# Attention stage: evacuation of the weighed sums, joining of their two partition halves, and spreading of the per-head loads

A Trainium2 kernel in raw Bass, reviewed for correctness before it was run.

## The reference

~~~python
import jax, jax.numpy as jnp
from jax import lax
import numpy as np
D_MODEL = 1024
BATCH = 1
SEQ = 2048
DEPTH = 2
CHUNK = 64
N_MIXERS = 2
N_ATTN_LAYERS = (DEPTH + 1) // 2
N_RNN_LAYERS = DEPTH // 2
ATTN_HEADS = 16
ATTN_HEAD_DIM = D_MODEL // ATTN_HEADS
ATTN_WIDTH = ATTN_HEADS * ATTN_HEAD_DIM
Q_BLOCK = 128
RNN_WIDTH = D_MODEL
RNN_BLOCK_WIDTH = 256
RNN_BLOCKS = RNN_WIDTH // RNN_BLOCK_WIDTH
CONV_WIDTH = 4
LRU_C = 8.0
DEEPNORM_ALPHA = (2.0 * DEPTH) ** 0.25
DEEPNORM_BETA = (8.0 * DEPTH) ** -0.25
LN_EPS = 1e-5
kernel_name = "fox_rglru_deepnorm_hybrid"
def layer_norm(x, g, b):
    xf = x.astype(jnp.float32)
    mu = jnp.mean(xf, axis=-1, keepdims=True)
    var = jnp.mean(jnp.square(xf - mu), axis=-1, keepdims=True)
    y = (xf - mu) * lax.rsqrt(var + LN_EPS) * g.astype(jnp.float32) + b.astype(jnp.float32)
    return y.astype(x.dtype)
def forgetting_attention(x, w_in, b_f, w_out):
    B, S, _ = x.shape
    H, Dh = ATTN_HEADS, ATTN_HEAD_DIM
    proj = jnp.einsum("bsd,de->bse", x, w_in)
    q, k, v, gate = jnp.split(proj[..., :4 * ATTN_WIDTH], 4, axis=-1)
    f_logit = proj[..., 4 * ATTN_WIDTH:].astype(jnp.float32) + b_f.astype(jnp.float32)
    cum = jnp.cumsum(jax.nn.log_sigmoid(f_logit), axis=1).transpose(0, 2, 1)
    def heads(t):
        return t.reshape(B, S, H, Dh).transpose(0, 2, 1, 3)
    q = heads(q) * (Dh ** -0.5)
    k = heads(k)
    v = heads(v)
    outs = []
    for blk in range(S // Q_BLOCK):
        q0 = blk * Q_BLOCK
        q1 = q0 + Q_BLOCK
        s = jnp.einsum("bhqd,bhkd->bhqk", q[:, :, q0:q1], k[:, :, :q1]).astype(jnp.float32)
        s = s + cum[:, :, q0:q1, None] - cum[:, :, None, :q1]
        causal = (q0 + jnp.arange(Q_BLOCK))[:, None] >= jnp.arange(q1)[None, :]
        p = jax.nn.softmax(jnp.where(causal, s, -jnp.inf), axis=-1)
        outs.append(jnp.einsum("bhqk,bhkd->bhqd", p.astype(v.dtype), v[:, :, :q1]))
    o = jnp.concatenate(outs, axis=2).transpose(0, 2, 1, 3).reshape(B, S, ATTN_WIDTH)
    return jnp.einsum("bse,ed->bsd", o * jax.nn.silu(gate), w_out)
def rglru_block(x, w_in, conv_w, conv_b, w_a, b_a, w_i, b_i, lam, w_out):
    B, S, _ = x.shape
    proj = jnp.einsum("bsd,de->bse", x, w_in)
    u, gate = jnp.split(proj, 2, axis=-1)
    u_pad = jnp.pad(u, ((0, 0), (CONV_WIDTH - 1, 0), (0, 0)))
    u = conv_b + sum(u_pad[:, tap:tap + S] * conv_w[tap] for tap in range(CONV_WIDTH))
    ub = u.reshape(B, S, RNN_BLOCKS, RNN_BLOCK_WIDTH)
    r = jax.nn.sigmoid(jnp.einsum("bsnc,ncd->bsnd", ub, w_a).reshape(B, S, RNN_WIDTH) + b_a)
    i = jax.nn.sigmoid(jnp.einsum("bsnc,ncd->bsnd", ub, w_i).reshape(B, S, RNN_WIDTH) + b_i)
    log_a = -LRU_C * r.astype(jnp.float32) * jax.nn.softplus(-lam.astype(jnp.float32))
    a = jnp.exp(log_a)
    bterm = jnp.sqrt(-jnp.expm1(2.0 * log_a)) * (i * u).astype(jnp.float32)
    def combine(left, right):
        a1, b1 = left
        a2, b2 = right
        return a1 * a2, a2 * b1 + b2
    _, h = lax.associative_scan(combine, (a, bterm), axis=1)
    y = h.astype(x.dtype) * jax.nn.silu(gate)
    return jnp.einsum("bse,ed->bsd", y, w_out)
def setup_inputs(seed: int = 0) -> dict:
    key = jax.random.key(seed)
    ks = jax.random.split(key, 16)
    nA, nR = N_ATTN_LAYERS, N_RNN_LAYERS
    f32 = jnp.float32
    x = jax.random.normal(ks[0], (BATCH, SEQ, D_MODEL), f32)
    ln_g = 1.0 + 0.02 * jax.random.normal(ks[1], (DEPTH, D_MODEL), f32)
    ln_b = 0.02 * jax.random.normal(ks[2], (DEPTH, D_MODEL), f32)
    attn_w_in = jax.random.normal(ks[3], (nA, D_MODEL, 4 * ATTN_WIDTH + ATTN_HEADS), f32) * D_MODEL ** -0.5
    attn_b_f = jax.random.uniform(ks[4], (nA, ATTN_HEADS), f32, 1.0, 4.0)
    attn_w_out = jax.random.normal(ks[5], (nA, ATTN_WIDTH, D_MODEL), f32) * (ATTN_WIDTH ** -0.5 * DEEPNORM_BETA)
    rnn_w_in = jax.random.normal(ks[6], (nR, D_MODEL, 2 * RNN_WIDTH), f32) * D_MODEL ** -0.5
    rnn_conv_w = jax.random.normal(ks[7], (nR, CONV_WIDTH, RNN_WIDTH), f32) * CONV_WIDTH ** -0.5
    rnn_conv_b = 0.02 * jax.random.normal(ks[8], (nR, RNN_WIDTH), f32)
    rnn_w_a = jax.random.normal(ks[9], (nR, RNN_BLOCKS, RNN_BLOCK_WIDTH, RNN_BLOCK_WIDTH), f32) * RNN_BLOCK_WIDTH ** -0.5
    rnn_b_a = 0.02 * jax.random.normal(ks[10], (nR, RNN_WIDTH), f32)
    rnn_w_i = jax.random.normal(ks[11], (nR, RNN_BLOCKS, RNN_BLOCK_WIDTH, RNN_BLOCK_WIDTH), f32) * RNN_BLOCK_WIDTH ** -0.5
    rnn_b_i = 0.02 * jax.random.normal(ks[12], (nR, RNN_WIDTH), f32)
    a0 = jax.random.uniform(ks[13], (nR, RNN_WIDTH), f32, 0.9, 0.999)
    rnn_lambda = jnp.log(a0) - jnp.log1p(-a0)
    rnn_w_out = jax.random.normal(ks[14], (nR, RNN_WIDTH, D_MODEL), f32) * (RNN_WIDTH ** -0.5 * DEEPNORM_BETA)
    return {
        "x": x, "ln_g": ln_g, "ln_b": ln_b,
        "attn_w_in": attn_w_in, "attn_b_f": attn_b_f, "attn_w_out": attn_w_out,
        "rnn_w_in": rnn_w_in, "rnn_conv_w": rnn_conv_w, "rnn_conv_b": rnn_conv_b,
        "rnn_w_a": rnn_w_a, "rnn_b_a": rnn_b_a, "rnn_w_i": rnn_w_i, "rnn_b_i": rnn_b_i,
        "rnn_lambda": rnn_lambda, "rnn_w_out": rnn_w_out,
    }
def reference(x, ln_g, ln_b, attn_w_in, attn_b_f, attn_w_out, rnn_w_in, rnn_conv_w,
              rnn_conv_b, rnn_w_a, rnn_b_a, rnn_w_i, rnn_b_i, rnn_lambda, rnn_w_out):
    for layer in range(DEPTH):
        idx = layer // N_MIXERS
        if layer % N_MIXERS == 0:
            h = forgetting_attention(x, attn_w_in[idx], attn_b_f[idx], attn_w_out[idx])
        else:
            h = rglru_block(x, rnn_w_in[idx], rnn_conv_w[idx], rnn_conv_b[idx],
                            rnn_w_a[idx], rnn_b_a[idx], rnn_w_i[idx], rnn_b_i[idx],
                            rnn_lambda[idx], rnn_w_out[idx])
        x = layer_norm(DEEPNORM_ALPHA * x + h, ln_g[layer], ln_b[layer])
    return x
_drawn_inputs = setup_inputs
def setup_inputs(seed=0):
    import zlib
    import numpy as np
    out = dict(_drawn_inputs(seed))
    spreads = {}
    factors = {'rnn_conv_b': 5.87, 'rnn_b_a': 64.0, 'rnn_b_i': 55.859}
    for name, (base, spread) in spreads.items():
        noise = np.random.default_rng([zlib.crc32(name.encode()), seed]).standard_normal(out[name].shape)
        drawn = base * np.exp(spread * noise) if base else spread * noise
        out[name] = __import__('jax').numpy.asarray(drawn.astype(out[name].dtype))
    for name, factor in factors.items():
        out[name] = (out[name] * factor).astype(out[name].dtype)
    return out
~~~

## The kernel before

This version passed the check below.

Parts that the change does not touch are left out, as marked.

~~~python
import itertools
from contextlib import ExitStack
import concourse.bass as bass
from concourse import mybir
P = 128
BANK = 512
ALU = mybir.AluOpType
ACT = mybir.ActivationFunctionType
F32 = mybir.dt.float32
F32R = mybir.dt.float32r
BF16 = mybir.dt.bfloat16
AX_X = mybir.AxisListType.X
HEADS = 16
HEAD_DIM = 64
CONV_WIDTH = 4
LRU_C = 8.0
LN_EPS = 1e-5
ALPHA = (2.0 * 2) ** 0.25
STRIP = 256
MASKED = 1e30
class Alloc:
    def __init__(self, nc, ctx, stage):
        self.nc, self.ctx, self.stage = nc, ctx, stage
    def sb(self, name, shape, dt=F32):
        return self.ctx.enter_context(self.nc.sbuf_tensor(f"{self.stage}_{name}", shape, dt))
    def ps(self, name, shape, dt=F32):
        return self.ctx.enter_context(self.nc.psum_tensor(f"{self.stage}_{name}", shape, dt))
    def sem(self, name):
        return self.nc.alloc_semaphore(f"{self.stage}_{name}")
def raw(ap):
    return ap.bitcast(F32)
HELD = {}
def project(nc, stage, x, w, groups, gate_bias=None, cum=None):
# ... lines 34 to 37 left out
    ident = HELD["ident"] = HELD["memory"].enter_context(nc.sbuf_tensor("ident", [P, P], F32))
    S, D = x.shape
    KC = D // P
    ST = S // P
    NS = S // BANK
    MT = STRIP // P
    TILES = MT * NS
    RING = 4
    EARLY = 2 * TILES
    WARM = 6
    w_v = w.rearrange("(c p) f -> p c f", p=P)
    strips = [(kind, col + j * STRIP, j, dst, g) for g, (kind, col, n, dst) in enumerate(groups) for j in range(n)]
    LAST = len(strips)
    FS = [kind for kind, *_ in strips].index("rows")
    WIDE = STRIP + HEADS
    SOFT = (FS + 1) * TILES + RING
# ... lines 54 to 67 left out
    with ExitStack() as ctx:
# ... lines 69 to 117 left out
        def sync(sp, behind):
# ... lines 119 to 171 left out
            for strip in range(2, LAST):
                if strip + 1 < LAST:
                    load_strip(strip + 1)
                for q in range(TILES):
                    store(strip * TILES + q)
                    if strip == LAST - 1:
                        behind(q)
        def gpsimd(pool):
            nc.gpsimd.memset(ident[:, :], 0.0).then_inc(ident_ready, 1)
            pool.wait_ge(ident_ready, 1)
            nc.gpsimd.affine_select(out=ident[:, :], in_=ident[:, :], compare_op=ALU.not_equal, fill=1.0, base=0,
                                    pattern=[[-1, P]], channel_multiplier=1).then_inc(ident_ready, 1)
            first = (slice(None), slice(None), slice(0, P))
            pool.wait_ge(w_loaded[0], 16)
            nc.gpsimd.tensor_copy(wh[0][first], wst[first]).then_inc(w_first, 1)
            pool.wait_ge(w_first, 1)
            nc.gpsimd.tensor_tensor(wl[0][first], wst[first], raw(wh[0][first]), ALU.subtract).then_inc(w_first, 1)
            for n in range(NS):
                pool.wait_ge(f_dve, 6 * n + 7)
# ... lines 191 to 282 left out
        def scalar(act):
            def high(t):
                for b in range(2):
                    act.wait_ge(x_turned, 2 * t + b + 1)
                    nc.scalar.activation(xh[:, 4 * b:4 * b + 4, t * P:(t + 1) * P], tps[(2 * t + b) % 4][:, :, :],
                                         ACT.Copy).then_inc(high_out, 1)
            def evacuate(t):
                kind, _, _, _, g = strips[place(t)[0]]
# ... lines 291 to 296 left out
                if place(t)[0] == FS:
# ... lines 298 to 300 left out
                    nc.scalar.activation(out[:, 0], heads(wide(t, 0)), ACT.Copy)
                    nc.scalar.activation(out[:, 1], heads(wide(t, 1)), ACT.Copy).then_inc(evac_h, 1)
                    return
                nc.scalar.activation(out, source(kind, s), func, scale=scale).then_inc(evac_h, 1)
# ... lines 305 to 334 left out
        def vector(dve, behind):
# ... lines 336 to 352 left out
            def take_low(t):
# ... lines 354 to 364 left out
                if scale != 1.0:
                    nc.vector.scalar_tensor_tensor(out=lo, in0=source(kind, s), scalar=scale, in1=raw(hi),
                                                   op0=ALU.mult, op1=ALU.subtract).then_inc(evac_l, 1)
                else:
                    nc.vector.tensor_tensor(lo, source(kind, s), raw(hi), ALU.subtract).then_inc(evac_l, 1)
# ... lines 370 to 375 left out
            def forget_sums(n):
# ... lines 377 to 383 left out
                dve.wait_ge(f_dve, 6 * n + 3)
                nc.vector.tensor_tensor_scan(fcum, fe, fo, last[:, 0:1], ALU.add, ALU.add).then_inc(f_scan, 1)
                dve.wait_ge(f_scan, n + 1)
                nc.vector.tensor_copy(f_out[n][0].bitcast(F32R), fcum).then_inc(f_dve, 1)
                nc.vector.tensor_scalar(f_out[n][2].bitcast(F32R), fcum, -1.0, None, ALU.mult).then_inc(f_dve, 1)
                dve.wait_ge(f_dve, 6 * n + 5)
                nc.vector.tensor_tensor(f_out[n][1], fcum, f_out[n][0], ALU.subtract).then_inc(f_dve, 1)
                dve.wait_ge(f_dve, 6 * n + 6)
                nc.vector.tensor_scalar(f_out[n][3], f_out[n][1], -1.0, None, ALU.mult).then_inc(f_dve, 1)
            for t in range(4):
                low(t)
# ... lines 395 to 417 left out
        HELD["project"] = {
            "programs": (sync, gpsimd, tensor, scalar, vector), "last": LAST - 1,
            "products": lambda e: e.wait_ge(products, LAST * TILES),
            "out": lambda e: e.wait_ge(evac_h, LAST * TILES),
            "strip": lambda e, strip: e.wait_ge(products, tile_done(strip)),
            "weights": lambda e: e.wait_ge(w_split, piece(LAST - 1)),
            "stored": lambda e, strips: [e.wait_ge(stored[s], 16 * strips * TILES // RING) for s in range(RING)],
            "forget": lambda e: (e.wait_ge(f_stored, 64 * NS), e.wait_ge(f_prod, NS)),
            "summed": lambda e: (e.wait_ge(f_dve, 6 * NS + 1), e.wait_ge(f_scan, NS)),
        }
def wait(engine, sem, value):
    if not isinstance(value, int) or value > 0:
        engine.wait_ge(sem, value)
def attend(nc, stage, qs, ks, vs, gs, cum, ys):
    pa, ident = HELD.pop("project"), HELD["ident"]
    pa_sync, pa_gpsimd, pa_tensor, pa_scalar, pa_vector = pa["programs"]
    S = qs.shape[2]
    D = qs.shape[1]
    QT = S // P
    GT = QT // 2
    GW = 2 * P
    STEPS = 2 * QT
    GROUPS = 2 * GT
    PAIRS = D // HEAD_DIM // 2
    PB = BANK // P
    TENSOR_ROWS = ("VTTVTVTSVVVT", "S", "STTVVTVVVVTVTTVVTV", "SV", "STVVVVVVTVSVVVVTVVV", "SVVVVVS", "SVTS",
                   "STVTS", "STVVSTVSTV", "STSVTTSV", "SVSTTS", "SVVTSVSTVV", "SVSTVSTVVVSV", "STTSSTVVVVTSVT",
                   "STVSVTSVTVVST", "SVVTSVVVVSS")
    VECTOR_ROWS = ("LXLLLL", "XLLL", "XLLLL", "X", "XLX", "XLX", "XLX", "XLX", "XLXLXLL", "XXLXL", "XXLX", "XLXXL",
                   "XLXXLLX", "XLLXLXLXL", "XLXLXLXL", "XXLLXLX")
    n_chunks = [(s % QT) // PB + 1 for s in range(STEPS)]
    first = [sum(n_chunks[:s]) for s in range(STEPS)]
    CH = sum(n_chunks)
    ROWS = 4
    TURN_LAG = 3
    SKIP = 3
    SB, TB = 2, 4
    HG = GT // 2
    LAG = 4
    AR = LAG + 2
    ALL = GROUPS * PAIRS
    assert CH % SB == 0 and CH % TB == 0 and GROUPS % 4 == 0
    def chunks_before(it, s):
        return it * CH + first[s] if s >= 0 else it * CH - CH + first[s + STEPS]
    def width(s, j):
        return min(BANK, (s % QT + 1) * P - j * BANK)
    with ExitStack() as ctx:
        a = Alloc(nc, ctx, stage)
        q1, q2, k1, k2, val, probs, ph, pl = ({} for _ in range(8))
        def rows(t, name, k, dt=F32R):
            t[k] = a.sb(f"{name}{k}", [P, S], dt)
        def values(k):
            val[k] = a.sb(f"val{k}", [P, QT, P], F32R)
        def turned_rows(t, name, k):
            t[k] = a.sb(f"{name}{k}", [P, QT, GW], F32R)
        rows(q1, "q1_", 0)
# ... lines 474 to 482 left out
        values(1)
        rows(probs, "probs", 1, F32)
        rows(k2, "k2_", 0)
        values(0)
        turned_rows(ph, "ph", 1)
        turned_rows(pl, "pl", 1)
        for k in range(2, ROWS):
            rows(probs, "probs", k, F32)
        gate = a.sb("gate", [HEAD_DIM, 4, GW])
        low_sum = a.sb("low_sum", [HEAD_DIM, 2, GW])
        scale = a.sb("scale", [HEAD_DIM, 2, HG, GW])
        att = a.sb("att", [HEAD_DIM, AR, GW])
        y = a.sb("y", [HEAD_DIM, GW])
        yh = a.sb("yh", [HEAD_DIM, 2, GW], F32R)
        yl = a.sb("yl", [HEAD_DIM, 2, GW], F32R)
        rden_rows = a.sb("rden_rows", [2 * HG, 2, P])
        a.sb("free", [P, 5 * P])
        mask = a.sb("mask", [P, BANK])
        least = a.sb("least", [P, ROWS, PB])
        den = a.sb("den", [P, 2, 2 * HG])
        rden = a.sb("rden", [P, 2, 2 * HG])
        sps = [a.ps(f"sps{i}", [P, BANK]) for i in range(SB)]
        tps = [a.ps(f"tps{i}", [P, PB, P]) for i in range(TB)]
        ops = [a.ps(f"ops{i}", [P, 2, GW]) for i in range(2)]
        inverse_sums = nc.dram_tensor("inverse_sums", (2, HG * GW), F32, kind="Internal").ap()
        def result(n):
            if n < ALL - LAG:
                return yh[:, n % 2, :], yl[:, n % 2, :]
            return scale[:, n // HG % 2, n % HG, :].bitcast(F32R), gate[:, n % 4, :].bitcast(F32R)
        waited = a.sem("waited")
        const_ready = a.sem("const_ready")
        ones_ready = [a.sem(f"ones_ready{i}") for i in range(2)]
# ... lines 515 to 524 left out
        high_out = a.sem("high_out")
        low_out = a.sem("low_out")
        weighed = a.sem("weighed")
        rden_ready = a.sem("rden_ready")
        rden_turned = a.sem("rden_turned")
        rden_out = a.sem("rden_out")
        rden_stored = a.sem("rden_stored")
        scale_loaded = [a.sem(f"scale_loaded{i}") for i in range(2)]
        moved = a.sem("moved")
        summed = a.sem("summed")
        scaled = a.sem("scaled")
        gated = a.sem("gated")
        y_ready = a.sem("y_ready")
        def sync(sp, behind):
            def head_rows(h):
                return slice(h * HEAD_DIM, (h + 1) * HEAD_DIM) if isinstance(h, int) else bass.ds(h * HEAD_DIM, HEAD_DIM)
            def load_first_head(q):
                lo, hi, A = slice(0, HEAD_DIM), slice(HEAD_DIM, P), HEAD_DIM
                if q == 0:
# ... lines 544 to 547 left out
                for c in range(q, q + 1):
# ... lines 549 to 551 left out
                                     (q2[0][lo, at], qs[1, lo, at]), (k2[0][lo, at], ks[0, lo, at])):
                        sp.dma_start(raw(dst), src).then_inc(first_rows[c], 16)
                    if c == 0:
                        sp.wait_ge(ones_ready[0], 2)
                    for dst, k in ((q2[0][A + 2:A + 4, at], 2), (k2[0][A:A + 2, at], 0)):
                        sp.dma_start(raw(dst), cum[k:k + 2, 0:1, at].rearrange("k h s -> (k h) s"))\
                            .then_inc(first_rows[c], 16)
                    sp.dma_start(raw(val[0][:, c * PB:(c + 1) * PB, :]),
                                 vs[at, 0:1, :].rearrange("(t p) h e -> p t (h e)", p=P)).then_inc(first_val[c], 16)
            def load_head(it, hp):
                h = 2 * it + hp
                rows = head_rows(h)
                one = bass.ds(h, 1) if not isinstance(h, int) else slice(h, h + 1)
                wait(sp, scored, chunks_before(it, QT * (hp + 1)) - CH if hp == 0 else it * CH)
                wait(sp, weighed, it * GROUPS - GT if hp == 0 else it * GROUPS)
                sp.sem_inc(waited, 1)
                lo, hi = slice(0, HEAD_DIM), slice(HEAD_DIM, P)
                A = HEAD_DIM
                for n, (dst, src) in enumerate(((q1[hp][lo, :], qs[0, rows, :]), (q1[hp][hi, :], qs[0, rows, :]),
                                 (k1[hp][lo, :], ks[0, rows, :]), (k1[hp][hi, :], ks[1, rows, :]),
                                 (q2[hp][lo, :], qs[1, rows, :]), (k2[hp][lo, :], ks[0, rows, :]),
                                 (q2[hp][A + 2:A + 4, :], cum[2:4, one, :].rearrange("k h s -> (k h) s")),
                                 (k2[hp][A:A + 2, :], cum[0:2, one, :].rearrange("k h s -> (k h) s")))):
                    if n == 6 and hp and isinstance(it, int) and it == 0:
                        sp.wait_ge(ones_ready[1], 2)
                    sp.dma_start(raw(dst), src).then_inc(head_loaded[hp], 16)
                sp.dma_start(raw(val[hp][:, :, :]), vs[:, one, :].rearrange("(t p) h e -> p t (h e)", p=P))\
                    .then_inc(val_loaded[hp], 16)
            def load_gate(n):
                h, c = n // GT, n % GT * GW
                wait(sp, gated, 2 * (n - 3))
                sp.dma_start(gate[:, n % 4, :], gs[head_rows(h), c:c + GW]).then_inc(gate_loaded[n % 4], 16)
            def store_rden(f):
                sp.wait_ge(rden_out, f + 1)
                sp.dma_start(inverse_sums[f % 2].rearrange("(e p) -> e p", p=P), rden_rows[:, f % 2, :])\
                    .then_inc(rden_stored, 16)
            def load_scale(f):
                wait(sp, gated, 2 * HG * (f - 1))
                sp.wait_ge(rden_stored, 16 * (f + 1))
                sp.dma_start(scale[:, f % 2, :, :].rearrange("p g s -> p (g s)"),
                             inverse_sums[f % 2].partition_broadcast(HEAD_DIM)).then_inc(scale_loaded[f % 2], 16)
            def store_y(n):
                h, c = n // GT, n % GT * GW
                sp.wait_ge(y_ready, n + 1)
                for l, t in enumerate(result(n)):
                    sp.dma_start(ys[l, head_rows(h), c:c + GW], raw(t)).then_inc(y_stored[n % 2], 16)
            pa_sync(sp, lambda q: load_first_head(q) if q < S // BANK else None)
            pa["products"](sp)
            load_gate(0)
            load_gate(1)
            load_head(0, 1)
            pa["stored"](sp, pa["last"] + 1)
            for n in range(ALL):
                if n + 2 < ALL - LAG + 2:
                    load_gate(n + 2)
                if n == 0:
                    store_rden(0)
                    load_scale(0)
                if n % HG == HG - 2 and n + 2 < ALL:
                    store_rden(n // HG + 1)
                if n % HG == HG - 1 and n + 1 < ALL:
                    load_scale(n // HG + 1)
                store_y(n)
                if n == ALL - LAG - 1:
                    for m in range(ALL - LAG + 2, ALL):
                        load_gate(m)
                behind(n)
                ahead = n + LAG + 1
                if ahead % GROUPS == 0 and ahead < ALL:
                    load_head(ahead // GROUPS, 1)
                if ahead % GROUPS == GT and ahead // GROUPS + 1 < PAIRS:
                    load_head(ahead // GROUPS + 1, 0)
        def gpsimd(pool):
            pa_gpsimd(pool)
            pa["summed"](pool)
            pa["stored"](pool, 12)
            nc.gpsimd.memset(mask[:, :], 0.0).then_inc(const_ready, 1)
            pool.wait_ge(const_ready, 1)
            nc.gpsimd.affine_select(out=mask[:, BANK - P:], in_=mask[:, BANK - P:], compare_op=ALU.is_ge, fill=MASKED,
                                    base=0, pattern=[[-1, P]], channel_multiplier=1).then_inc(const_ready, 1)
            pa["products"](pool)
            pool.wait_ge(const_ready, 2)
            nc.gpsimd.memset(raw(q2[1][HEAD_DIM:HEAD_DIM + 4, :]), 1.0).then_inc(ones_ready[1], 1)
            pool.wait_ge(ones_ready[1], 1)
            nc.gpsimd.memset(raw(k2[1][HEAD_DIM:HEAD_DIM + 4, :]), 1.0).then_inc(ones_ready[1], 1)
            pool.wait_ge(ones_ready[1], 2)
            pa["stored"](pool, pa["last"] + 1)
            def add_halves(n):
                pool.wait_ge(moved, 2 * n + 2)
                nc.gpsimd.tensor_tensor(att[:, n % AR, :], att[:, n % AR, :], low_sum[:, n % 2, :], ALU.add)\
                    .then_inc(summed, 1)
            def finish(n):
                b, f = n % 2, n // HG
                pool.wait_ge(gate_loaded[n % 4], 16 * (n // 4 + 1))
                pool.wait_ge(scale_loaded[f % 2], 16 * (f // 2 + 1))
                nc.gpsimd.tensor_tensor(gate[:, n % 4, :], scale[:, f % 2, n % HG, :], gate[:, n % 4, :], ALU.mult)\
                    .then_inc(scaled, 1)
                wait(pool, y_stored[b], 32 * (n // 2))
                wait(pool, scaled, n + 1)
                wait(pool, summed, n + 1)
                wait(pool, y_ready, n)
                nc.gpsimd.tensor_tensor(yh[:, b, :], att[:, n % AR, :], gate[:, n % 4, :], ALU.mult).then_inc(gated, 1)
                nc.gpsimd.tensor_tensor(y[:, :], att[:, n % AR, :], gate[:, n % 4, :], ALU.mult).then_inc(gated, 1)
                wait(pool, gated, 2 * n + 2)
                nc.gpsimd.tensor_tensor(yl[:, b, :], y[:, :], raw(yh[:, b, :]), ALU.subtract).then_inc(y_ready, 1)
            for n in range(ALL):
                add_halves(n)
                if n >= LAG:
                    finish(n - LAG)
        def tensor(pe):
            pa_tensor(pe)
            def score(it, s, j):
# ... lines 664 to 667 left out
                elif i == 0 and j == 0:
                    wait(pe, head_loaded[hp], 128 * (it + hp))
                c = first[s] + j
                w = width(s, j)
                out = sps[c % SB][:, 0:w]
                wait(pe, scores_out, it * CH + c - SB + 1)
                keys = slice(j * BANK, j * BANK + w)
                K = HEAD_DIM + 4
                nc.tensor.matmul(out, q1[hp][:, i * P:(i + 1) * P], k1[hp][:, keys], start=True, stop=False)
                nc.tensor.matmul(out, q2[hp][0:K, i * P:(i + 1) * P], k2[hp][0:K, keys], start=False, stop=True)\
                    .then_inc(scored, 1)
            def turn(it, s, j):
                if j == 0:
                    wait(pe, probs_ready, it * STEPS + s + 1)
                c = first[s] + j
                wait(pe, low_out, it * CH + c - TB + 1)
                if it == 0 and c == 0:
                    pa["out"](pe)
# ... lines 686 to 689 left out
            def weigh(it, g, lo, hi):
                hp, gh, b = g // GT, g % GT, g % 2
                KT = 2 * gh + 2
                if lo == 0:
                    if isinstance(it, int) and it == 0 and hp == 0:
                        if gh % 2 == 0:
                            pe.wait_ge(first_val[gh // 2], 16)
                    elif gh == 0:
                        wait(pe, val_loaded[hp], 16 * (it + hp))
                    wait(pe, low_out, it * CH + first[2 * g + 1] + n_chunks[2 * g + 1])
                    wait(pe, moved, 2 * (it * GROUPS + g - 1))
                    if g % HG == 0:
                        wait(pe, rden_out, (it * GROUPS + g) // HG)
                for kt in range(lo, hi):
                    c0 = P if kt == KT - 1 else 0
                    for t in (ph, pl):
                        mm = nc.tensor.matmul(ops[b][:, 0, c0:GW], val[hp][:, kt, :], t[b][:, kt, c0:GW],
                                              start=(kt == 0 and t is ph), stop=(kt == KT - 1 and t is pl))
                if hi == KT:
                    mm.then_inc(weighed, 1)
                    if g % HG == HG - 2:
                        f = (it * GROUPS + g) // HG
                        wait(pe, rden_ready, f + 1)
                        nc.tensor.transpose(ops[b][0:2 * HG, 1, 0:P], rden[:, f % 2, :], ident[:, :]).then_inc(rden_turned, 1)
            def chunk_stream():
                for it in range(PAIRS):
# ... lines 716 to 750 left out
        def scalar(act, beside):
            pa_scalar(act)
            pa["products"](act)
            def exps(it, s):
                i, g = s % QT, s // 2
                w = (i + 1) * P
                wait(act, scores_out, it * CH + first[s] + n_chunks[s])
                f = (it * GROUPS + g) // HG
                wait(act, rden_ready, f - 1)
                nc.scalar.activation(probs[s % ROWS][:, 0:w], probs[s % ROWS][:, 0:w], ACT.Exp,
                                     bias=least[:, s % ROWS, n_chunks[s] - 1:n_chunks[s]], scale=-1.0,
                                     accum_out=den[:, f % 2, s % (2 * HG):s % (2 * HG) + 1]).then_inc(probs_ready, 1)
            def high(it, s, j):
                i, g = s % QT, s // 2
                if j == 0:
                    wait(act, weighed, it * GROUPS + g - 1)
                c, n = first[s] + j, width(s, j) // P
                wait(act, turned, it * CH + c + 1)
                nc.scalar.activation(ph[g % 2][:, j * PB:j * PB + n, i % 2 * P:(i % 2 + 1) * P],
                                     tps[c % TB][:, 0:n, :], ACT.Copy).then_inc(high_out, 1)
            def move(it, g):
                n, b = it * GROUPS + g, g % 2
                act.wait_ge(weighed, n + 1)
                if n == 0:
                    pa["stored"](act, pa["last"] + 1)
                if n % HG == HG - 2:
                    f = n // HG
                    act.wait_ge(rden_turned, f + 1)
                    wait(act, rden_stored, 16 * (f - 1))
                    nc.scalar.activation(rden_rows[:, f % 2, :], ops[b][0:2 * HG, 1, 0:P], ACT.Copy).then_inc(rden_out, 1)
                wait(act, summed, n - 1)
                wait(act, gated, 2 * (n - AR + 1))
                nc.scalar.activation(att[:, n % AR, :], ops[b][0:HEAD_DIM, 0, :], ACT.Copy).then_inc(moved, 1)
                nc.scalar.activation(low_sum[:, b, :], ops[b][HEAD_DIM:P, 0, :], ACT.Copy).then_inc(moved, 1)
            def step(it, s, begun):
                def at(d, run):
                    n = s - d
                    if n >= 0 and n < STEPS:
                        run(it, n)
                    elif n < 0 and begun:
                        run(it - 1, n + STEPS)
                at(TURN_LAG, lambda t, n: [high(t, n, j) for j in range(n_chunks[n])])
                at(1, exps)
# ... lines 794 to 804 left out
        def vector(dve, beside):
            def ones(strip):
                if strip == pa["last"] - 1:
                    pa["forget"](dve)
                    pa["strip"](dve, strip)
                    for t in (q2[0], k2[0]):
                        nc.vector.memset(raw(t[HEAD_DIM:HEAD_DIM + 4, :]), 1.0).then_inc(ones_ready[0], 1)
            pa_vector(dve, ones)
            pa["products"](dve)
            dve.wait_ge(const_ready, 2)
            def take(it, s, j):
                if j == 0:
                    wait(dve, turned, chunks_before(it, s - ROWS + 1))
                c, w = first[s] + j, width(s, j)
                wait(dve, scored, it * CH + c + 1)
                if j:
                    wait(dve, scores_out, it * CH + c)
                out, scores, found = probs[s % ROWS][:, j * BANK:j * BANK + w], sps[c % SB][:, 0:w], least[:, s % ROWS, j:j + 1]
                before = least[:, s % ROWS, j - 1:j] if j else None
                if j + 1 == n_chunks[s]:
                    nc.vector.tensor_tensor_reduce(out, scores, mask[:, BANK - w:], 1.0, before if j else 3 * MASKED,
                                                   ALU.add, ALU.min, found).then_inc(scores_out, 1)
                else:
                    nc.vector.tensor_scalar(out, scores, 1.0, before, ALU.mult, ALU.min, accum_out=found)\
                        .then_inc(scores_out, 1)
            def low(it, s, j):
                i, g = s % QT, s // 2
                c, n = first[s] + j, width(s, j) // P
                wait(dve, high_out, it * CH + c + 1)
                at = (slice(None), slice(j * PB, j * PB + n), slice(i % 2 * P, (i % 2 + 1) * P))
                nc.vector.tensor_tensor(pl[g % 2][at], tps[c % TB][:, 0:n, :], raw(ph[g % 2][at]), ALU.subtract)\
# ... lines 836 to 849 left out
            def finish(n):
                f = n // HG
                dve.wait_ge(y_ready, n)
                dve.wait_ge(gate_loaded[n % 4], 16 * (n // 4 + 1))
                dve.wait_ge(scale_loaded[f % 2], 16 * (f // 2 + 1))
                nc.vector.tensor_tensor(gate[:, n % 4, :], scale[:, f % 2, n % HG, :], gate[:, n % 4, :], ALU.mult)\
                    .then_inc(scaled, 1)
                dve.wait_ge(scaled, n + 1)
                dve.wait_ge(summed, n + 1)
                high_, low_ = result(n)
                nc.vector.tensor_tensor(high_, att[:, n % AR, :], gate[:, n % 4, :], ALU.mult).then_inc(gated, 1)
                nc.vector.tensor_tensor(y[:, :], att[:, n % AR, :], gate[:, n % 4, :], ALU.mult).then_inc(gated, 1)
                dve.wait_ge(gated, 2 * n + 2)
                nc.vector.tensor_tensor(low_, y[:, :], raw(high_), ALU.subtract).then_inc(y_ready, 1)
            def step(it, s, begun):
                def at(d, run):
                    n = s - d
                    if n >= 0 and n < STEPS:
                        run(it, n)
                    elif n < 0 and begun:
                        run(it - 1, n + STEPS)
# ... lines 871 to 893 left out
                finish(n)
        HELD["attend"] = {
            "programs": (sync, gpsimd, tensor, scalar, vector),
            "scored": lambda e: e.wait_ge(scored, (PAIRS - 1) * CH + first[QT]),
            "last_scored": lambda e: e.wait_ge(scored, PAIRS * CH),
            "weighed": lambda e, n: e.wait_ge(weighed, n),
            "turned": lambda e: e.wait_ge(turned, PAIRS * CH),
            "scores_out": lambda e: e.wait_ge(scores_out, PAIRS * CH),
            "low_out": lambda e: e.wait_ge(low_out, PAIRS * CH),
            "moved": lambda e: (e.wait_ge(moved, 2 * ALL), e.wait_ge(rden_out, ALL // HG)),
            "stored": lambda e, n: [e.wait_ge(y_stored[b], 32 * ((n - b) // 2 + 1)) for b in range(2)],
            "groups": ALL, "half": GT,
        }
def merge(nc, stage, ys, w_out, x, ln_g, ln_b, out):
    HELD["merge"] = (ys, w_out, x, ln_g, ln_b)
def recur(nc, stage, us, gs, conv_w, conv_b, w_a, b_a, w_i, b_i, lam, w_out, x1, ln_g, ln_b, out):
    w_in = HELD.pop("w_in")
    ys0, w_out0, x0, ln_g0, ln_b0 = HELD.pop("merge")
    at, ident = HELD.pop("attend"), HELD["ident"]
    at_sync, at_gpsimd, at_tensor, at_scalar, at_vector = at["programs"]
    GROUPS = at["groups"]
    S, D = x1.shape
    ys1 = nc.dram_tensor("y_gated", (2, D, S), F32, kind="Internal").ap()
    KC, ST = D // P, S // P
    NC = S // BANK
    BLOCKS = w_a.shape[0]
    CT = 2
    STEPS = BLOCKS * NC
    STRIPS = 4 * BLOCKS
    TILES = STRIPS * NC
    RING = 4
    HALO = CONV_WIDTH - 1
    NPAR = CONV_WIDTH + 4
    KT = D // P
    EARLY = 2 * NC
    LATE = TILES - 2 * NC
    DH = D // BANK
    YW = 2 * P
    WP = 4
    CP = KC // WP
    KEPT = ST // 2
# ... lines 935 to 972 left out
    with ExitStack() as ctx:
# ... lines 974 to 1093 left out
        def _(sp):
# ... lines 1095 to 1150 left out
            def load_gate(n):
                wait(sp, y_split, 2 * n)
                stored_through(sp, tile_of(n // NC * 4 + 3, n % NC))
                sp.dma_start(gate[:, :, :], g_v[:, features(n), positions(n)]).then_inc(g_loaded, 16)
            def store_y(n):
                for k, y in enumerate((yh, yl)):
# ... lines 1157 to 1297 left out
        def _(pool):
            def scale_rows(r, n):
                m = ST * r + n
                pool.wait_ge(normed, m + 1)
                nc.gpsimd.tensor_tensor(residual(r, n), residual(r, n), gain[:, :], ALU.mult).then_inc(gained, 1)
                pool.wait_ge(gained, m + 1)
                nc.gpsimd.tensor_tensor(residual(r, n), residual(r, n), shift[:, :], ALU.add).then_inc(shifted, 1)
            at_gpsimd(pool)
            pool.wait_ge(p_loaded, 32)
# ... lines 1307 to 1309 left out
            for j in range(BLOCKS):
                wait(pool, convolved, j * NC * HALO * CT)
                nc.gpsimd.memset(u[:, :, 0:HALO], 0.0).then_inc(clear, 1)
            pool.wait_ge(p_loaded, 64)
            for n in range(ST - 1):
                scale_rows(1, n)
        @block.tensor
        def _(pe):
            def part(r, n, c, halves=range(DH)):
                for h in halves:
                    for k, (l, w) in enumerate(((0, 0), (0, 1), (1, 0))):
# ... lines 1321 to 1324 left out
            def merge_tile(r, n):
# ... lines 1326 to 1328 left out
                if r == 0:
                    pe.wait_ge(summed, (n - 4 if n < 6 else n - 2) + 1)
                elif n < 2:
                    pe.wait_ge(evac, LATE + 2 * NC - 2 + 2 * n)
                else:
                    pe.wait_ge(summed, ST + n - 1)
                if r and n == ST - 1:
                    for h in range(DH):
# ... lines 1337 to 1359 left out
            def project_tile(t):
# ... lines 1361 to 1363 left out
                if t < RING:
                    pe.wait_ge(summed, ST - 1 + t // 2)
                if t < EARLY:
                    pe.wait_ge(high_out, 8 * c + 8)
# ... lines 1368 to 1398 left out
            for n in range(RING, ST):
                merge_tile(0, n)
                if n == RING:
                    pe.wait_ge(rows_loaded, 80)
                    pe.wait_ge(summed, RING)
                    nc.tensor.transpose(gps(1, 1)[:, 0:NPAR * KT], rows[:, :], ident[0:NPAR * KT, 0:NPAR * KT])\
                        .then_inc(par_turned, 1)
# ... lines 1406 to 1425 left out
        TAP, CB, BA, BI, LAM = 0, CONV_WIDTH, CONV_WIDTH + 1, CONV_WIDTH + 2, CONV_WIDTH + 3
        T_ABS, T_EXP, T_ONE, T_LN, T_DIFF, T_SAME, T_REC, T_SP = range(8)
        @block.scalar
        def _(act):
            def weights_high(r, c):
                act.wait_ge(m_loaded[c // CP], 16 * CP * (r + 1))
                nc.scalar.activation(m_block(r, xh, c), m_block(r, xl_raw, c), ACT.Copy).then_inc(m_high, 1)
            def deviation(r, n):
                act.wait_ge(stat, (ST * r + n + 1) * (DH + 2))
                nc.scalar.activation(rstd[:, n % 2, 0:1], mean_var[:, n % 2, 1:2], ACT.Sqrt).then_inc(rooted_rows, 1)
            def high(t):
                for b in range(2):
                    act.wait_ge(x_turned, 2 * t + b + 1)
                    nc.scalar.activation(chunk(xh, t // 4)[:, 4 * b:4 * b + 4, t % 4 * P:(t % 4 + 1) * P],
                                         tps((2 * t + b) % 4), ACT.Copy).then_inc(high_out, 1)
            def evacuate(t):
                strip, _ = place(t)
# ... lines 1443 to 1453 left out
            def nonlinear(n):
                act.wait_ge(gates, n + 1)
                if n == 0:
                    act.wait_ge(decay_ready, 2)
                    act.wait_ge(x_turned, 2 * ST)
                    for s in range(RING):
                        act.wait_ge(m_stored[s], 16 * (ST // RING))
                wait(act, gated, n)
                for k, (v, bias) in enumerate(((r_, BA), (i_, BI))):
                    for t in range(CT):
# ... lines 1464 to 1531 left out
        def _(dve):
# ... lines 1533 to 1537 left out
            T = lambda k: tiny[:, k, :]
# ... lines 1539 to 1542 left out
            def add_rows(r, n):
# ... lines 1544 to 1547 left out
                nc.vector.scalar_tensor_tensor(out=row, in0=row, scalar=ALPHA, in1=m_psum(r, n)[:, :, :],
                                               op0=ALU.mult, op1=ALU.add).then_inc(summed, 1)
                dve.wait_ge(summed, m + 1)
                for h in range(DH):
                    nc.vector.bn_stats(stats[:, b, h, :], row[:, h, :]).then_inc(stat, 1)
# ... lines 1553 to 1557 left out
            def norm_rows(r, n):
# ... lines 1559 to 1562 left out
                nc.vector.tensor_scalar(residual(r, n), residual(r, n), mean_var[:, b, 0:1], rstd[:, b, 1:2],
                                        ALU.subtract, ALU.mult).then_inc(normed, 1)
            def last_rows():
                n, m, b = ST - 1, 2 * ST - 1, (ST - 1) % 2
# ... lines 1567 to 1569 left out
                for h in range(DH):
                    dve.wait_ge(m_products, m + h + 1)
                    nc.vector.scalar_tensor_tensor(out=halves[:, h, :], in0=halves[:, h, :], scalar=ALPHA,
                                                   in1=m_psum(1, n)[:, h, :], op0=ALU.mult, op1=ALU.add).then_inc(summed, 1)
                    dve.wait_ge(summed, m + h + 1)
                    nc.vector.bn_stats(stats[:, b, h, :], halves[:, h, :]).then_inc(stat, 1)
                dve.wait_ge(stat, m * (DH + 2) + DH)
# ... lines 1577 to 1583 left out
                for h in range(DH):
                    cols = slice(h * BANK, (h + 1) * BANK)
                    nc.vector.scalar_tensor_tensor(out=halves[:, h, :], in0=halves[:, h, :], scalar=mean_var[:, b, 0:1],
                                                   in1=gain[:, cols], op0=ALU.subtract, op1=ALU.mult).then_inc(normed, 1)
                    dve.wait_ge(normed, m + h + 1)
                    nc.vector.scalar_tensor_tensor(out=halves[:, h, :], in0=halves[:, h, :], scalar=rstd[:, b, 1:2],
                                                   in1=shift[:, cols], op0=ALU.mult, op1=ALU.add).then_inc(last_shifted, 1)
            def low(t):
                for b in range(2):
# ... lines 1593 to 1739 left out
_INS = ["x", "ln_g", "ln_b", "attn_w_in", "attn_b_f", "attn_w_out", "rnn_w_in", "rnn_conv_w", "rnn_conv_b",
        "rnn_w_a", "rnn_b_a", "rnn_w_i", "rnn_b_i", "rnn_lambda", "rnn_w_out"]
def build(nc, t, out):
    _, S, D = t["x"].shape
    x = t["x"].rearrange("b s d -> (b s) d")
    out = out.rearrange("b s d -> (b s) d")
    def dram(name, shape):
        return nc.dram_tensor(name, shape, F32, kind="Internal").ap()
# ... lines 1748 to 1760 left out
def kernel(**inputs):
# ... lines 1762 to 1767 left out
    for name in _INS:
        v = _np.ascontiguousarray(inputs[name])
        arrays[f"in_{name}"] = v
        args[name] = nc.dram_tensor(f"in_{name}", v.shape, _mybir.dt.from_np(v.dtype), kind="ExternalInput").ap()
    out = nc.dram_tensor("out", inputs["x"].shape, F32, kind="ExternalOutput").ap()
# ... lines 1773 to 1776 left out
~~~

## The change

Each weighed group leaves PSUM as two 64-partition halves that must be added. The change replaces ScalarE's two half-height copies with one 128-partition copy into a taller `att`. A DMA on the sync queue then carries the upper half down into a four-slot `low_sum`, where GpSimd adds it as before. The last four groups keep the direct two-copy path to avoid the DMA latency at the tail, and `moves(n)` counts `moved` for both regimes. Head loads are also cut into three parts over three loop trips so that the folds are not queued behind nine large transfers.

~~~diff
--- before.py
+++ after.py
@@ -454,14 +454,17 @@
     SB, TB = 2, 4
     HG = GT // 2
     LAG = 4
     AR = LAG + 2
+    FOLDS = 4
     ALL = GROUPS * PAIRS
     assert CH % SB == 0 and CH % TB == 0 and GROUPS % 4 == 0
     def chunks_before(it, s):
         return it * CH + first[s] if s >= 0 else it * CH - CH + first[s + STEPS]
     def width(s, j):
         return min(BANK, (s % QT + 1) * P - j * BANK)
+    def moves(n):
+        return n + max(n - (ALL - LAG), 0)
     with ExitStack() as ctx:
         a = Alloc(nc, ctx, stage)
         q1, q2, k1, k2, val, probs, ph, pl = ({} for _ in range(8))
         def rows(t, name, k, dt=F32R):
@@ -488,16 +491,16 @@
         turned_rows(pl, "pl", 1)
         for k in range(2, ROWS):
             rows(probs, "probs", k, F32)
         gate = a.sb("gate", [HEAD_DIM, 4, GW])
-        low_sum = a.sb("low_sum", [HEAD_DIM, 2, GW])
+        low_sum = a.sb("low_sum", [HEAD_DIM, FOLDS, GW])
         scale = a.sb("scale", [HEAD_DIM, 2, HG, GW])
-        att = a.sb("att", [HEAD_DIM, AR, GW])
+        att = a.sb("att", [P, AR, GW])
         y = a.sb("y", [HEAD_DIM, GW])
         yh = a.sb("yh", [HEAD_DIM, 2, GW], F32R)
         yl = a.sb("yl", [HEAD_DIM, 2, GW], F32R)
         rden_rows = a.sb("rden_rows", [2 * HG, 2, P])
-        a.sb("free", [P, 5 * P])
+        a.sb("free", [P, P])
         mask = a.sb("mask", [P, BANK])
         least = a.sb("least", [P, ROWS, PB])
         den = a.sb("den", [P, 2, 2 * HG])
         rden = a.sb("rden", [P, 2, 2 * HG])
@@ -530,8 +533,9 @@
         rden_out = a.sem("rden_out")
         rden_stored = a.sem("rden_stored")
         scale_loaded = [a.sem(f"scale_loaded{i}") for i in range(2)]
         moved = a.sem("moved")
+        folded = [a.sem(f"folded{i}") for i in range(FOLDS)]
         summed = a.sem("summed")
         scaled = a.sem("scaled")
         gated = a.sem("gated")
         y_ready = a.sem("y_ready")
@@ -557,27 +561,31 @@
                         sp.dma_start(raw(dst), cum[k:k + 2, 0:1, at].rearrange("k h s -> (k h) s"))\
                             .then_inc(first_rows[c], 16)
                     sp.dma_start(raw(val[0][:, c * PB:(c + 1) * PB, :]),
                                  vs[at, 0:1, :].rearrange("(t p) h e -> p t (h e)", p=P)).then_inc(first_val[c], 16)
-            def load_head(it, hp):
+            def load_head(it, hp, pieces=range(9)):
                 h = 2 * it + hp
                 rows = head_rows(h)
                 one = bass.ds(h, 1) if not isinstance(h, int) else slice(h, h + 1)
-                wait(sp, scored, chunks_before(it, QT * (hp + 1)) - CH if hp == 0 else it * CH)
-                wait(sp, weighed, it * GROUPS - GT if hp == 0 else it * GROUPS)
-                sp.sem_inc(waited, 1)
+                if 0 in pieces:
+                    wait(sp, scored, chunks_before(it, QT * (hp + 1)) - CH if hp == 0 else it * CH)
+                    wait(sp, weighed, it * GROUPS - GT if hp == 0 else it * GROUPS)
+                    sp.sem_inc(waited, 1)
                 lo, hi = slice(0, HEAD_DIM), slice(HEAD_DIM, P)
                 A = HEAD_DIM
                 for n, (dst, src) in enumerate(((q1[hp][lo, :], qs[0, rows, :]), (q1[hp][hi, :], qs[0, rows, :]),
                                  (k1[hp][lo, :], ks[0, rows, :]), (k1[hp][hi, :], ks[1, rows, :]),
                                  (q2[hp][lo, :], qs[1, rows, :]), (k2[hp][lo, :], ks[0, rows, :]),
                                  (q2[hp][A + 2:A + 4, :], cum[2:4, one, :].rearrange("k h s -> (k h) s")),
                                  (k2[hp][A:A + 2, :], cum[0:2, one, :].rearrange("k h s -> (k h) s")))):
+                    if n not in pieces:
+                        continue
                     if n == 6 and hp and isinstance(it, int) and it == 0:
                         sp.wait_ge(ones_ready[1], 2)
                     sp.dma_start(raw(dst), src).then_inc(head_loaded[hp], 16)
-                sp.dma_start(raw(val[hp][:, :, :]), vs[:, one, :].rearrange("(t p) h e -> p t (h e)", p=P))\
-                    .then_inc(val_loaded[hp], 16)
+                if 8 in pieces:
+                    sp.dma_start(raw(val[hp][:, :, :]), vs[:, one, :].rearrange("(t p) h e -> p t (h e)", p=P))\
+                        .then_inc(val_loaded[hp], 16)
             def load_gate(n):
                 h, c = n // GT, n % GT * GW
                 wait(sp, gated, 2 * (n - 3))
                 sp.dma_start(gate[:, n % 4, :], gs[head_rows(h), c:c + GW]).then_inc(gate_loaded[n % 4], 16)
@@ -594,14 +602,20 @@
                 h, c = n // GT, n % GT * GW
                 sp.wait_ge(y_ready, n + 1)
                 for l, t in enumerate(result(n)):
                     sp.dma_start(ys[l, head_rows(h), c:c + GW], raw(t)).then_inc(y_stored[n % 2], 16)
+            def fold(n):
+                sp.wait_ge(moved, moves(n + 1))
+                wait(sp, summed, n - FOLDS + 1)
+                sp.dma_start(low_sum[:, n % FOLDS, :], att[HEAD_DIM:P, n % AR, :]).then_inc(folded[n % FOLDS], 16)
             pa_sync(sp, lambda q: load_first_head(q) if q < S // BANK else None)
             pa["products"](sp)
             load_gate(0)
             load_gate(1)
             load_head(0, 1)
             pa["stored"](sp, pa["last"] + 1)
+            for n in range(LAG + 1):
+                fold(n)
             for n in range(ALL):
                 if n + 2 < ALL - LAG + 2:
                     load_gate(n + 2)
                 if n == 0:
@@ -610,18 +624,21 @@
                 if n % HG == HG - 2 and n + 2 < ALL:
                     store_rden(n // HG + 1)
                 if n % HG == HG - 1 and n + 1 < ALL:
                     load_scale(n // HG + 1)
+                if n + LAG + 1 < ALL - LAG:
+                    fold(n + LAG + 1)
                 store_y(n)
                 if n == ALL - LAG - 1:
                     for m in range(ALL - LAG + 2, ALL):
                         load_gate(m)
                 behind(n)
                 ahead = n + LAG + 1
-                if ahead % GROUPS == 0 and ahead < ALL:
-                    load_head(ahead // GROUPS, 1)
-                if ahead % GROUPS == GT and ahead // GROUPS + 1 < PAIRS:
-                    load_head(ahead // GROUPS + 1, 0)
+                part = ahead % GT
+                if part < 3 and ahead % GROUPS < GT and ahead < ALL:
+                    load_head(ahead // GROUPS, 1, range(3 * part, 3 * part + 3))
+                if part < 3 and ahead % GROUPS >= GT and ahead // GROUPS + 1 < PAIRS:
+                    load_head(ahead // GROUPS + 1, 0, range(3 * part, 3 * part + 3))
         def gpsimd(pool):
             pa_gpsimd(pool)
             pa["summed"](pool)
             pa["stored"](pool, 12)
@@ -636,10 +653,13 @@
             nc.gpsimd.memset(raw(k2[1][HEAD_DIM:HEAD_DIM + 4, :]), 1.0).then_inc(ones_ready[1], 1)
             pool.wait_ge(ones_ready[1], 2)
             pa["stored"](pool, pa["last"] + 1)
             def add_halves(n):
-                pool.wait_ge(moved, 2 * n + 2)
-                nc.gpsimd.tensor_tensor(att[:, n % AR, :], att[:, n % AR, :], low_sum[:, n % 2, :], ALU.add)\
+                pool.wait_ge(moved, moves(n + 1))
+                if n < ALL - LAG:
+                    pool.wait_ge(folded[n % FOLDS], 16 * (n // FOLDS + 1))
+                high_ = att[0:HEAD_DIM, n % AR, :]
+                nc.gpsimd.tensor_tensor(high_, high_, low_sum[:, n % FOLDS, :], ALU.add)\
                     .then_inc(summed, 1)
             def finish(n):
                 b, f = n % 2, n // HG
                 pool.wait_ge(gate_loaded[n % 4], 16 * (n // 4 + 1))
@@ -649,10 +669,10 @@
                 wait(pool, y_stored[b], 32 * (n // 2))
                 wait(pool, scaled, n + 1)
                 wait(pool, summed, n + 1)
                 wait(pool, y_ready, n)
-                nc.gpsimd.tensor_tensor(yh[:, b, :], att[:, n % AR, :], gate[:, n % 4, :], ALU.mult).then_inc(gated, 1)
-                nc.gpsimd.tensor_tensor(y[:, :], att[:, n % AR, :], gate[:, n % 4, :], ALU.mult).then_inc(gated, 1)
+                nc.gpsimd.tensor_tensor(yh[:, b, :], att[0:HEAD_DIM, n % AR, :], gate[:, n % 4, :], ALU.mult).then_inc(gated, 1)
+                nc.gpsimd.tensor_tensor(y[:, :], att[0:HEAD_DIM, n % AR, :], gate[:, n % 4, :], ALU.mult).then_inc(gated, 1)
                 wait(pool, gated, 2 * n + 2)
                 nc.gpsimd.tensor_tensor(yl[:, b, :], y[:, :], raw(yh[:, b, :]), ALU.subtract).then_inc(y_ready, 1)
             for n in range(ALL):
                 add_halves(n)
@@ -696,9 +716,9 @@
                             pe.wait_ge(first_val[gh // 2], 16)
                     elif gh == 0:
                         wait(pe, val_loaded[hp], 16 * (it + hp))
                     wait(pe, low_out, it * CH + first[2 * g + 1] + n_chunks[2 * g + 1])
-                    wait(pe, moved, 2 * (it * GROUPS + g - 1))
+                    wait(pe, moved, moves(it * GROUPS + g - 1))
                     if g % HG == 0:
                         wait(pe, rden_out, (it * GROUPS + g) // HG)
                 for kt in range(lo, hi):
                     c0 = P if kt == KT - 1 else 0
@@ -777,12 +797,15 @@
                     f = n // HG
                     act.wait_ge(rden_turned, f + 1)
                     wait(act, rden_stored, 16 * (f - 1))
                     nc.scalar.activation(rden_rows[:, f % 2, :], ops[b][0:2 * HG, 1, 0:P], ACT.Copy).then_inc(rden_out, 1)
-                wait(act, summed, n - 1)
                 wait(act, gated, 2 * (n - AR + 1))
-                nc.scalar.activation(att[:, n % AR, :], ops[b][0:HEAD_DIM, 0, :], ACT.Copy).then_inc(moved, 1)
-                nc.scalar.activation(low_sum[:, b, :], ops[b][HEAD_DIM:P, 0, :], ACT.Copy).then_inc(moved, 1)
+                if n < ALL - LAG:
+                    nc.scalar.activation(att[:, n % AR, :], ops[b][:, 0, :], ACT.Copy).then_inc(moved, 1)
+                else:
+                    wait(act, summed, n - FOLDS + 1)
+                    nc.scalar.activation(att[0:HEAD_DIM, n % AR, :], ops[b][0:HEAD_DIM, 0, :], ACT.Copy).then_inc(moved, 1)
+                    nc.scalar.activation(low_sum[:, n % FOLDS, :], ops[b][HEAD_DIM:P, 0, :], ACT.Copy).then_inc(moved, 1)
             def step(it, s, begun):
                 def at(d, run):
                     n = s - d
                     if n >= 0 and n < STEPS:
@@ -856,10 +879,10 @@
                     .then_inc(scaled, 1)
                 dve.wait_ge(scaled, n + 1)
                 dve.wait_ge(summed, n + 1)
                 high_, low_ = result(n)
-                nc.vector.tensor_tensor(high_, att[:, n % AR, :], gate[:, n % 4, :], ALU.mult).then_inc(gated, 1)
-                nc.vector.tensor_tensor(y[:, :], att[:, n % AR, :], gate[:, n % 4, :], ALU.mult).then_inc(gated, 1)
+                nc.vector.tensor_tensor(high_, att[0:HEAD_DIM, n % AR, :], gate[:, n % 4, :], ALU.mult).then_inc(gated, 1)
+                nc.vector.tensor_tensor(y[:, :], att[0:HEAD_DIM, n % AR, :], gate[:, n % 4, :], ALU.mult).then_inc(gated, 1)
                 dve.wait_ge(gated, 2 * n + 2)
                 nc.vector.tensor_tensor(low_, y[:, :], raw(high_), ALU.subtract).then_inc(y_ready, 1)
             def step(it, s, begun):
                 def at(d, run):
@@ -899,9 +922,9 @@
             "weighed": lambda e, n: e.wait_ge(weighed, n),
             "turned": lambda e: e.wait_ge(turned, PAIRS * CH),
             "scores_out": lambda e: e.wait_ge(scores_out, PAIRS * CH),
             "low_out": lambda e: e.wait_ge(low_out, PAIRS * CH),
-            "moved": lambda e: (e.wait_ge(moved, 2 * ALL), e.wait_ge(rden_out, ALL // HG)),
+            "moved": lambda e: (e.wait_ge(moved, moves(ALL)), e.wait_ge(rden_out, ALL // HG)),
             "stored": lambda e, n: [e.wait_ge(y_stored[b], 32 * ((n - b) // 2 + 1)) for b in range(2)],
             "groups": ALL, "half": GT,
         }
 def merge(nc, stage, ys, w_out, x, ln_g, ln_b, out):
~~~

## The check

The check is the build for the chip, then a run in the instruction-level simulator with its race detector on. The run must end, and the outputs must be finite and agree with the reference within bounds. The ways it can end:

A. it passes
B. a data race: two accesses to the same memory (SBUF, PSUM or DRAM) that nothing orders, a PSUM bank conflict among them
C. a semaphore race: a wait that different increments can meet, or an increment or clear that is not ordered with a wait and can change what the wait sees
D. deadlock or hang: instructions wait on each other for ever, whether the build finds the cycle, the simulator stops, or the run times out
E. NaN or inf turns up in an output or on the way
F. wrong values: finite, but they differ from the reference by more than the check allows
G. a read of memory that was never written or still holds another tile's data, or an access out of bounds
H. the build refuses the kernel: no space, an operand or instruction that the hardware rules do not allow, or a check of the builder such as low-precision accumulation
I. the chip stops the program with an error

## The review, before the run

Numbers used: QT=16, GT=8, GROUPS=16, PAIRS=8, ALL=128, HG=4, LAG=4, AR=6, FOLDS=4, CH=80.

**`moved` counts.** Groups 0..123 add one and groups 124..127 add two, 132 in all. `moves(124)=124`, `moves(125)=126` and `moves(128)=132`, so every boundary agrees. PE's `moves(it * GROUPS + g - 1)` means group n-2 has left the same `ops` bank. At n=126 it waits for 126, which is both copies of group 124. At n=0 the argument is negative and `wait` skips it. The exported `"moved"` is updated too.

**`att` slots.** The write for n reuses the slot of n-6. `wait(act, gated, 2 * (n - AR + 1))` means both products of n-6 are done. GpSimd reached them only after `folded` and `add_halves(n-6)`, so the fold's DMA read of partitions 64..127 is ordered transitively. The in-place add touches only partitions 0..63.

**`low_sum` slots.** `fold(n)` waits `summed >= n-3`, so `add_halves(n-4)` has read the slot. The tail copies on ScalarE use the same bound. The last fold into each slot (120..123) is covered because GpSimd waited for it before raising `summed`.

**`folded` semaphores.** There is one per slot. `fold(n+4)` cannot issue until `add_halves(n)` has passed its wait. The Trainium skill's "DMA: Bandwidth & Descriptors" asks for one semaphore per in-flight slot, and this has it. Folds 0..4 precede the loop, and trips 0..118 issue 5..123, so all 124 appear exactly once.

**Deadlock on the sync queue.**
- Prologue folds need moves 0..4, none of which needs `gated`. Move 6 is the first that does. It needs `finish(0)`, hence `load_scale(0)`, which trip 0 issues before `fold(5)`.
- In trip n, `fold(n+5)` needs move n+5, hence `finish(n-1)` and `add_halves(n+3)`. That uses `fold(n+3)` from trip n-2 and `store_y(n-3)`, both earlier. When n-1 is a multiple of four, the needed `load_scale` was issued in trip n-2.

**Split head loads.** Parts 0, 1 and 2 cover pieces 0-2, 3-5 and 6-8, so `head_loaded` still gains 128 and `val_loaded` 16 per head. The reuse waits are in part 0, and later parts follow on the same queue. The last part issues after the fold of the head's third group. By the V counts in `TENSOR_ROWS`, that group is begun in row 9 and finished in row 11. PE needs its move before weighing the fifth group around row 12, and the next head's first score is in row 16. There is no cycle.

**Space.** `low_sum` grows from 2 KiB to 4 KiB per partition and `free` shrinks from 2560 to 512 bytes. The total and the address of `mask`, which is filled early over project memory, are unchanged. `att` gains partitions but no bytes per partition.

**Overlay with project.** `scale`, `att`, `y`, `yh`, `yl` and `rden_rows` shift by 2 KiB. Each is first written after `pa["products"]` and a full `pa["stored"]`, or behind `moved`, which follows them.

**Operands and values.** `ops[b][:, 0, :]` is fully written: `val[hp][:, kt, :]` gives 128 output rows and kt=0 covers all 256 columns. Each bank still has one reader, ordered by `moved`. The fold moves [64,256] F32 between SBUF tensors. The add has the same operands as before, so the values do not change.

**Least trust.** The overlay with the recurrent stage deserves the least trust. Its early loads and computation run inside attention through `behind` and `beside`, and its layout is not shown. `yl` and `rden_rows` now occupy 2 KiB that used to be `free`. A later-stage buffer filled early there would race. A second route is a `behind(n)` wait that depends on groups further ahead: new folds allow `weighed` to reach about n+10, against n+11 before. Waits matching the five-group lead of `load_head` fit. The preserved `mask` address suggests `free` was padding, but no visible line proves it.

Chances: A 70%, B 13%, C 2%, D 8%, E 1%, F 2%, G 2%, H 2%, I 0%.

Forecast: A.

## The result

The version passed the check. It also gave the right result on a Trainium2 chip.

## Which parts matter

Each of these was run through the same check:

- the change without its part at lines 565 to 579 (from `wait(sp, scored, chunks_before(it, QT * (hp + 1)) - CH if hp == 0 else`) of the kernel before: failed with a data race ("RaceCondition: Single-core race (core 0) / WRITE(at_q1_0) without proper synchronization with prior op WRITE(at_q1_0) that updates at_head_loaded0 to 16, but this WRITE only waited on at_head_loaded0 >= 0. Both are SDMA packets (numbered per (queue, engine) ring, over the whole run, in the order their producers registered them): prior is packets on HWDGE queue of SP (qSPDynamicHW) engines 0,1,2,3,4,5,6,7,8,9,10,11,12,13,14,15 (#236 on engine 0); current is packets on HWDGE queue of SP (qSPDynamicHW) engines 0,1,2,3,4,5,6,7,8,9,10,11,12,13,14,15 (#249 on ")
- the change without its part at lines 620 to 654 (from `if ahead % GROUPS == 0 and ahead < ALL:`) of the kernel before: was refused by the build ("AssertionError: tensor_tensor partition size mismatch: AP[0] has 128 partitions, AP[2] has 64 partitions /   line 1316, in recur: @block.gpsimd /   line 1324, in _: at_gpsimd(pool)")
- the change without its part at lines 700 to 903 (from `wait(pe, moved, 2 * (it * GROUPS + g - 1))`) of the kernel before: was refused by the build ("AssertionError: activation partition size mismatch: AP[0] has 128 partitions, AP[1] has 64 partitions /   line 815, in step: at(TURN_LAG + 3, lambda t, n: move(t, n // 2)) /   line 809, in at: run(it, n)")

## Why

**Upper half of `att`.** Up to group 123 ScalarE now writes all 128 partitions of a slot with one copy, and `fold(n)` reads partitions 64..127 by DMA after `sp.wait_ge(moved, moves(n + 1))`. The slot is next written by move n+6, behind `wait(act, gated, 2 * (n - AR + 1))`. GpSimd raises `gated` for group n only after `add_halves(n)` waited on `folded[n % FOLDS]`, so the DMA read has finished. The wait this change removes from the common path, `wait(act, summed, n - 1)`, guarded the old two-slot `low_sum`, which ScalarE no longer writes there.

**`low_sum`.** `fold(n)` waits for `summed` at n-3, so `add_halves(n-4)` has read the slot. The four tail groups carry the same bound on ScalarE. At the tail the remaining wait on `gated` already points the same way: move 124 waits for both products of group 118, which GpSimd issues after `add_halves(122)`, and so after group 120 was added. The bound on `summed` states that order directly instead of through GpSimd's program order (its removal was not run).

**Count of `moved`.** Groups 0..123 add one each and 124..127 add two, 132 in all, and `moves(128)` is 132. A stale `2 * (it * GROUPS + g - 1)` on PE would ask for 4 before group 3 is weighed. Only groups 0, 1 and 2 could have left by then, giving 3. Move 3 stands behind `act.wait_ge(weighed, n + 1)`, so PE would wait on itself (not run).

**Sync queue order.** The prologue issues folds 0..4, and trip n issues `fold(n + LAG + 1)` before `store_y(n)`. `store_y(0)` needs `finish(0)`, which GpSimd reaches after `add_halves(4)`, which needs fold 4. That fold comes earlier on the queue. A prologue one fold shorter, with the loop unchanged, would never issue fold 4 and would hang there (not run). In the other direction, fold 5 needs move 5, whose `gated` bound is 0, so it needs no later store.

**Split head loads.** Parts 0, 1 and 2 carry pieces 0-2, 3-5 and 6-8, so `head_loaded` still gains 128 per head and `val_loaded` 16. A run shows what the filter is for. Without the part in the body of `load_head`, the detector reported a `WRITE(at_q1_0)` unordered with a prior `WRITE(at_q1_0)`. This fits three calls that each issue every piece, so that the same rows are loaded again with nothing ordering the second load after the first.

**Operand heights.** Two runs show that both sides of the halves' hand-over must change together. With the old `add_halves`, the build refused 128 partitions against 64 in `tensor_tensor`. With the old `move`, it refused the same mismatch in `activation`. Both stopped at build, so neither tested the waits that were reverted alongside, such as PE's `moves` count or the wait on `folded`.

**Space.** `low_sum` gains 2048 bytes per partition and `free` gives up 2048. `att` doubles in partitions at the same bytes per partition, so `mask` and everything after it keep their addresses.

**What is not settled.** The layout of the recurrent stage is left out above. Its freedom from conflict with the shifted buffers rests on the passing race check, not on a visible line. No run removed one wait alone, so what each contributes is argued from the code.

## On a chip

A simulator pass leaves open whether these waits also hold on a real chip. The code waits for the full 16 on `folded`, which is what the Trainium skill's "DMA: Bandwidth & Descriptors" asks for. It also waits on `summed` before the products; the add and the products work on the same partitions 0..63, so the hazard between cores that the Trainium skill's "GPSIMD Engine Reference" describes, reading what a different core wrote, does not arise between them. The reported run on a Trainium2 chip gave the right result.

## The review in hindsight

The forecast was right. What decided it was the walk along the sync queue: "`fold(n+5)` needs move n+5, hence `finish(n-1)` and `add_halves(n+3)`", each traced to a DMA issued earlier on the queue. With the `moved` totals at 124, 126 and 132, this argued against a deadlock by numbers, though the forecast still left 8% on D.

The piece count, 128 on `head_loaded` and 16 on `val_loaded`, was also the right thing to check, since the run without the filter raced on `q1_0`.

The least trusted place, the overlay with the later stage, was named with its reason. It could not be closed from the visible lines, and the 13% on B reflects that. The pass shows no race there, but does not show whether `free` was plain padding. No real flaw stands out.

## What to carry to other kernels

When one engine's copy is replaced by a copy plus a DMA, recount every wait on the old semaphore, including those on other engines and those exported to later stages. Place each new DMA in its queue's order against the stores whose data depends on it. When a load is split over trips, check that each piece is issued exactly once and that the reuse waits come before the first piece: in the run without the piece filter, the detector reported a race on a repeated write.
